# A change to a kernel

A Trainium2 kernel in Tile. Each change is traced through the code before it is run; then its result is given, and at the end why.

## The inputs

From the reference program:

~~~python
D_MODEL = 2048
BATCH = 1
SEQ = 256
DEPTH = 1
N_MEM = 256
N_MIXERS = 2
EXPAND = 2
INNER = EXPAND * D_MODEL
XA_HEADS = 4
XA_WIDTH = INNER // 4
XA_DIM = XA_WIDTH // XA_HEADS
MIX_WIDTH = INNER - XA_WIDTH
DN_HEAD_DIM = 128
DN_V_HEADS = MIX_WIDTH // DN_HEAD_DIM
DN_QK_HEADS = DN_V_HEADS // 2
DN_QK_WIDTH = DN_QK_HEADS * DN_HEAD_DIM
DN_CONV = 4
DN_CHUNK = 64
DN_MIX_COLS = 2 * DN_QK_WIDTH + MIX_WIDTH + 2 * DN_V_HEADS
DN_PROJ = DN_MIX_COLS + XA_WIDTH + INNER
SB_HEAD_DIM = 128
SB_HEADS = MIX_WIDTH // SB_HEAD_DIM
SB_BLOCK = 128
SB_MIX_COLS = 3 * MIX_WIDTH
SB_PROJ = SB_MIX_COLS + XA_WIDTH + INNER
EPS = 1e-6
kernel_name = "hybrid_deltanet_stickbreaking_memxattn"
_drawn_inputs = setup_inputs
def setup_inputs(seed: int = 0) -> dict:
    key = jax.random.key(seed)
    ks = jax.random.split(key, 20)
    f32 = jnp.float32
    n_dn = (DEPTH + N_MIXERS - 1) // N_MIXERS
    n_sb = DEPTH // N_MIXERS
    def dense(k, shape, fan_in):
        return jax.random.normal(k, shape, f32) * fan_in ** -0.5
    def gain(k, shape):
        return 1.0 + 0.02 * jax.random.normal(k, shape, f32)
    dt = jnp.exp(jax.random.uniform(ks[10], (n_dn, DN_V_HEADS), f32,
                                    minval=math.log(1e-3), maxval=math.log(1e-1)))
    return {
        "x": jax.random.normal(ks[0], (BATCH, SEQ, D_MODEL), f32),
        "mem": jax.random.normal(ks[1], (BATCH, N_MEM, D_MODEL), f32),
        "norm_g": gain(ks[2], (DEPTH, D_MODEL)),
        "mem_norm_g": gain(ks[3], (D_MODEL,)),
        "mem_w_kv": dense(ks[4], (DEPTH, D_MODEL, 2 * XA_WIDTH), D_MODEL),
        "xa_q_norm_g": gain(ks[5], (DEPTH, XA_DIM)),
        "xa_k_norm_g": gain(ks[6], (DEPTH, XA_DIM)),
        "w_out": dense(ks[7], (DEPTH, INNER, D_MODEL), INNER),
        "dn_w_in": dense(ks[8], (n_dn, D_MODEL, DN_PROJ), D_MODEL),
        "dn_conv_w": dense(ks[9], (n_dn, DN_CONV, 2 * DN_QK_WIDTH + MIX_WIDTH), DN_CONV),
        "dn_a_log": jnp.log(jax.random.uniform(ks[11], (n_dn, DN_V_HEADS), f32, minval=1.0, maxval=16.0)),
        "dn_dt_bias": dt + jnp.log(-jnp.expm1(-dt)),
        "dn_out_norm_g": gain(ks[12], (n_dn, DN_HEAD_DIM)),
        "sb_w_in": dense(ks[13], (n_sb, D_MODEL, SB_PROJ), D_MODEL),
        "sb_q_norm_g": gain(ks[14], (n_sb, SB_HEAD_DIM)),
        "sb_k_norm_g": gain(ks[15], (n_sb, SB_HEAD_DIM)),
    }
def setup_inputs(seed=0):
    import zlib
    import numpy as np
    out = dict(_drawn_inputs(seed))
    spreads = {}
    factors = {'norm_g': 3.636,
     'mem_norm_g': 8.0,
     'xa_q_norm_g': 8.0,
     'xa_k_norm_g': 8.0,
     'dn_out_norm_g': 6.763}
    for name, (base, spread) in spreads.items():
        noise = np.random.default_rng([zlib.crc32(name.encode()), seed]).standard_normal(out[name].shape)
        drawn = base * np.exp(spread * noise) if base else spread * noise
        out[name] = __import__('jax').numpy.asarray(drawn.astype(out[name].dtype))
    for name, factor in factors.items():
        out[name] = (out[name] * factor).astype(out[name].dtype)
    return out
~~~

## The kernel

This version passes the check below. Parts that the changes do not touch are left out, as marked.

~~~python
import heapq
from contextlib import ExitStack
import concourse.bass as bass
import concourse.tile as tile
from concourse import mybir
from concourse._compat import with_exitstack
F32 = mybir.dt.float32
F32R = mybir.dt.float32r
AF = mybir.ActivationFunctionType
ALU = mybir.AluOpType
AX = mybir.AxisListType
PSUM = bass.MemoryType.PSUM
DRAM = bass.MemoryType.DRAM
D_MODEL = 2048
SEQ = 256
N_MEM = 256
NKT = D_MODEL // 128
NPAIR = 12
NB = 2
C = 128
EPS = 1e-6
P_NG, P_MG, P_GQ, P_GK, P_GO, P_AL, P_DT, P_CW = 0, 16, 32, 34, 36, 37, 38, 40
N_PRM = P_CW + 48 * 4
K_ID, K_MU, K_ONE = 0, 128, 256
N_CST = 257
LOOK = 2
WARM = 7
XPACE = 3.0
HOP = 0.25
PINNED = 45.0
SLACK = 0.7
POLL = 0.3
CALM = 1.6
INV_CALM = 1.2
GATE_CALM = 1.6
LATE_DECAY = ("q", 3)
SPLIT = ("q", 9)
PLAN = [("V", 0), ("V", 1)] * 6 + [("V", 0)] * 2 + [("V", 1)] * 2
PLAN += [("K", 0)] * 8 + [("K", 1)] * 8 + [("ab", 0)]
def _tiles(*ts):
    for t in ts:
        PLAN.extend([t, t])
for _t in range(8):
    _tiles(("x", _t))
for _t in range(6):
    _tiles(("k", _t))
    PLAN.extend([("Z", 6 + _t // 3)] * (3, 3, 2, 4, 4, 0)[_t])
for _t in range(3):
    PLAN.extend([("Z", _t)] * 8)
for _t in range(NPAIR):
    _tiles(("q", _t), ("v", 2 * _t), ("v", 2 * _t + 1))
    if _t < 2:
# ... lines 53 to 57 left out
STREAM = [_k for _k in PLAN if _k[0] != "Z"] + [("z", _t) for _t in range(32) for _ in range(2)]
N_PLAIN = len(PLAN) - 64
@with_exitstack
def hybrid_kernel(ctx: ExitStack, tc: tile.TileContext, x, xT, memT, W, prm_d, cst_d, out):
    nc = tc.nc
    now, fin = [0.0], [0.0]
    def pin(ins):
        return tc.keep_in_program_order(ins) if PINNED is None or now[0] < PINNED else ins
    class Pinned:
        def __init__(self, eng):
            self.eng = eng
        def __getattr__(self, op):
            return lambda *a, **k: pin(getattr(self.eng, op)(*a, **k))
    te, sy = Pinned(nc.tensor), Pinned(nc.sync)
    class Engine:
        def __init__(self, eng, cost):
            self.eng, self.cost, self.end, self.table = eng, cost, 0.0, None
        def run(self, t, after=0.0):
            self.end = max(self.end, now[0], after) + t
            fin[0] = max(fin[0], self.end)
        def __getattr__(self, op):
            def call(*a, **k):
                self.run(self.cost(self, op, a, k))
                return pin(getattr(self.eng, op)(*a, **k))
            return call
    def width(ap):
        n = 1
        for d in ap.shape[1:]:
            n *= d
        return n
    def ve_cost(e, op, a, k):
        o_ = k.get("in_", k.get("out", a[0] if a else None))
        rate = 6.5 if op == "reciprocal" else 0.52 if op == "memset" else 1.04
        return 0.08 + width(o_) * rate / 1000.0 + 0.05 * (op == "scalar_tensor_tensor")
    def se_cost(e, op, a, k):
        t = 0.06 + width(a[0]) * 0.835 / 1000.0 + 0.1 * ("accum_out" in k)
        t += 0.09 * (not isinstance(k.get("scale", 1.0), float))
        if op == "activation" and a[2] in (AF.Exp, AF.Silu):
            t += 1.3 * (e.table != a[2])
            e.table = a[2]
        return t
    ve, se = Engine(nc.vector, ve_cost), Engine(nc.scalar, se_cost)
    po = Engine(nc.gpsimd, lambda e, op, a, k: 0.6)
    class Transfers:
        def dma_start(self, *a, **k):
            fin[0] = max(fin[0], now[0] + 3.0)
            return sy.dma_start(*a, **k)
    sd = Transfers()
    cp = ctx.enter_context(tc.tile_pool(name="cp", bufs=1))
    stp = ctx.enter_context(tc.tile_pool(name="stp", bufs=5))
    wp = ctx.enter_context(tc.tile_pool(name="wp", bufs=4))
    s2p = ctx.enter_context(tc.tile_pool(name="s2p", bufs=66))
    smp = ctx.enter_context(tc.tile_pool(name="smp", bufs=3))
    ps = ctx.enter_context(tc.tile_pool(name="ps", bufs=1, space=PSUM))
    dp = ctx.enter_context(tc.tile_pool(name="dp", bufs=1, space=DRAM))
    def S2(name, shape, dt=F32):
        return s2p.tile([128] + list(shape), dt, name=name, tag="s2")
    def SM(name, shape, bufs=3, dt=F32):
        n = 1
        for d in shape:
            n *= d
        if n > 128:
            return smp.tile([128] + list(shape), dt, name=name, tag="s1k", bufs=12)
        if n > 16:
            return smp.tile([128] + list(shape), dt, name=name, tag="s512", bufs=3)
        return smp.tile([128] + list(shape), dt, name=name, tag=name, bufs=bufs)
    PB = {"pa": 2, "m": 2, "tr": 1, "A": 2, "B": 1}
    idle = {tag: [0.0] * n for tag, n in PB.items()}
    held = {}
    def PS(tag, name):
        idle[tag].remove(min(idle[tag]))
        pt = ps.tile([128, 512], F32, name=name, tag=tag, bufs=PB[tag])
        held[id(pt)] = (tag, pt)
        return pt
    def spare(tag, n=1):
        return sum(t <= now[0] for t in idle[tag]) >= n
    def give(pt, t):
        idle[held.pop(id(pt))[0]].append(t)
    def bank(tag, name):
        yield from until(lambda: spare(tag))
        return PS(tag, name)
    heap = []
    nproc = [0]
    def mm(o_, lhsT, rhs, start, stop):
        n = width(rhs)
        if rhs.dtype == F32:
            now[0] += {32: 0.015, 64: 0.038}.get(rhs.shape[0], max(0.19, 4 * n / 2400.0))
        else:
            now[0] += max(0.092, n / 2400.0 + 0.017)
        te.matmul(o_, lhsT, rhs, start=start, stop=stop)
    def tr(o_, i_):
        now[0] += 0.093
        te.transpose(o_, i_, ident)
    def spawn(gen, delay=0.0):
        nproc[0] += 1
        heapq.heappush(heap, (now[0] + delay, nproc[0], gen))
    def step_side():
        while heap and heap[0][0] <= now[0]:
            _, _, g = heapq.heappop(heap)
            fin[0] = now[0]
            try:
                d = next(g)
                spawn(g, max(fin[0] - now[0], 0.0) + HOP if d is None else d)
            except StopIteration:
                pass
    def until(cond):
        while not cond():
            yield POLL
    def pe_soon():
        yield max(fin[0] - now[0], 0.0) + SLACK
    def hold(cond):
        t = now[0]
        while not cond():
            now[0] += 0.1
            step_side()
            assert now[0] < t + 60
    def calm(queued=CALM):
        while ve.end > now[0] + queued:
            yield ve.end - now[0] - queued
    cst = cp.tile([128, N_CST], F32, name="cst", tag="cst")
    prm = cp.tile([128, N_PRM], F32, name="prm", tag="prm")
    ident = cst[:, K_ID : K_ID + 128]
    ones = cst[:, K_ONE : K_ONE + 1]
    mhalf = cp.tile([128, 8], F32, name="mhalf", tag="mhalf")
    ve.memset(mhalf, -0.5)
    gqk = cp.tile([128, 2], F32, name="gqk", tag="gqk")
    warm = cp.tile([128, 512], mybir.dt.bfloat16, name="warm", tag="warm")
    ve.memset(warm, 0.0)
    wps = ps.tile([128, 512], F32, name="warm", tag="B", bufs=PB["B"])
    for _ in range(WARM):
        te.matmul(wps, warm[:, 0:128], warm, start=True, stop=True)
    now[0] = 4.0
    def rsqrt(o_, i_, n):
        po.tensor_tensor(out=o_, in0=i_, in1=mhalf[:, 0:n], op=ALU.pow)
    wpos, plain, zpos = [0], [0], {}
    ahead, raws = [], []
    free = [0.0] * 5
    dma = [0.0]
    def wraw():
        n = wpos[0]
        st = stp.tile([128, 1024], F32, name="st", tag="st")
        kind, t = PLAN[n]
        src, dst = st, st
        if kind == "Z":
            s4 = zpos.get(t, 0)
            zpos[t] = s4 + 1
            u = N_PLAIN + 8 * t
            data = W[u : u + 8].rearrange("(t f) p c -> f p t c", f=2)[s4 // 4][:, :, s4 % 4 * 256 : s4 % 4 * 256 + 256]
            src = st.rearrange("p (t k c) -> p k t c", t=4, k=2)
            dst = st.rearrange("p (t c) -> p t c", t=4)
        else:
            data = W[plain[0]]
            plain[0] += 1
            if kind == "ab":
                src = st.rearrange("p (k c) -> p k c", c=64)
        dma[0] = max(dma[0], free.pop(0)) + 1.46
        if n == 0:
            for a in range(2):
                w = slice(a * 512, (a + 1) * 512)
                sy.dma_start(dst[:, w], data[:, w])
        else:
            sy.dma_start(dst, data)
            if 2 * n < NKT:
                mem_load(2 * n)
        wpos[0] += 1
        raws.append((n, kind, st, src, dma[0] + 2.0))
    def first_loads():
        mst[0] = S2("mst", [512])
        for a in range(2):
            w = slice(a * 256, (a + 1) * 256)
            pin(nc.scalar.dma_start(mst[0][:, w], memT[0][:, w]))
            if a == 0:
                pin(nc.scalar.dma_start(prm[:, 0:P_CW], prm_d[:, 0:P_CW]))
    def wnext():
        while wpos[0] < len(PLAN) and free:
            wraw()
        n, kind, st, src, landed = raws.pop(0)
        wt = wp.tile([128, 2, 1024], F32R, name="wt", tag="wt")
        hi, lo = wt[:, 0, :], wt[:, 1, :]
        if kind == "Z":
            hi, lo = [h.rearrange("p (k t c) -> p k t c", k=2, t=4) for h in (hi, lo)]
        if kind == "ab":
            v = wt.rearrange("p a (k c) -> p (a k c)", c=64).rearrange("p (k a c) -> p k a c", a=2, c=64)
            hi, lo = v[:, :, 0, :], v[:, :, 1, :]
        parts = 2 if n == 0 else 1
        for a in range(parts):
            w = slice(a * 1024 // parts, (a + 1) * 1024 // parts)
            se.run(0.06 + 0.87 / parts, landed)
            pin(se.eng.copy(hi[:, w] if parts > 1 else hi, st[:, w] if parts > 1 else src))
            if parts > 1:
                mem_prep(a)
            ve.run(0.08 + 1.07 / parts, se.end)
            pin(ve.eng.tensor_tensor(out=lo[:, w] if parts > 1 else lo, in0=st[:, w] if parts > 1 else src,
                                 in1=hi[:, w] if parts > 1 else hi, op=ALU.subtract))
        free.append(ve.end)
        ahead.append((wt, ve.end))
    def wload():
        while (raws or wpos[0] < len(PLAN)) and len(ahead) <= LOOK:
            wnext()
        wt, t = ahead.pop(0)
        now[0] = max(now[0], t)
        return wt
    hs = [None] * NKT
    def proj_a(done, tag="pa"):
        hold(lambda: spare(tag))
        pt = PS(tag, "pa")
        for kt in range(NKT):
            if kt % 8 == 0:
                wt = wload()
            hold(lambda: hs[kt] is not None)
            c = slice(kt % 8 * 128, (kt % 8 + 1) * 128)
            mm(pt, wt[:, 0, c], hs[kt].rearrange("p a t -> p (a t)"), start=(kt == 0), stop=False)
            mm(pt[:, 256:512], wt[:, 1, c], hs[kt][:, 0, :], start=False, stop=(kt == NKT - 1))
            if kt == NKT - 1:
                done(pt)
            yield kt % 8 == 7
    def proj_ab(done):
        hold(lambda: spare("B"))
        pt = PS("B", "pab")
        wt = wload().rearrange("p a k -> p (a k)")
        for kt in range(NKT):
            hold(lambda: hs[kt] is not None)
            mm(pt, wt[:, kt * 128 : (kt + 1) * 128], hs[kt].rearrange("p a t -> p (a t)"), start=(kt == 0), stop=(kt == NKT - 1))
            if kt == NKT - 1:
                done(pt)
            yield kt == NKT - 1
    def halves(pt):
        raw = S2("raw", [2, 256])
        se.copy(raw.rearrange("p a t -> p (a t)"), pt)
        give(pt, se.end)
        yield
        ve.tensor_tensor(out=raw[:, 0, :], in0=raw[:, 0, :], in1=raw[:, 1, :], op=ALU.add)
        yield
        return raw[:, 0, :]
    def proj_b(steps, act, tag, done, before=None):
# ... lines 293 to 318 left out
    def mem_load(k0):
        mst[k0 // 2] = S2("mst", [512])
        dma[0] += 0.75
        sy.dma_start(mst[k0 // 2], memT[k0 // 4][:, k0 % 4 * 256 : k0 % 4 * 256 + 512])
# ... lines 323 to 336 left out
    def mem_piece(s):
        if not ahead:
            wnext()
            wnext()
        for kt in memq.pop(0) if memq else ():
            mem_prep(kt)
    def m_act(kt, r):
        return ms[kt][:, 0, r * 128 : (r + 1) * 128], ms[kt][:, 1, r * 128 : (r + 1) * 128]
    msq = []
    def mean_sq(sq, cols):
        pss = yield from bank("tr", "pss")
        for r in range(2):
            mm(pss[:, r : r + 1], sq[:, r * 128 : (r + 1) * 128], ones, start=True, stop=True)
        yield 0.2
        ve.tensor_scalar(out=cols, in0=pss[:, 0:2], scalar1=1.0 / D_MODEL, scalar2=EPS, op0=ALU.mult, op1=ALU.add)
        give(pss, ve.end)
    msm = cp.tile([128, 6], F32, name="msm", tag="msm")
    vm = [[None] * 2 for _ in range(2)]
    ready = set()
    def mem_stats():
        sy.dma_start(cst, cst_d)
        sy.dma_start(prm[:, P_CW:], prm_d[:, P_CW:])
        ve.tensor_tensor(out=gqk, in0=prm[:, P_GQ : P_GQ + 2], in1=prm[:, P_GK : P_GK + 2], op=ALU.mult)
        for a in range(1, 8):
            yield from until(lambda: len(msq) > a)
            yield
            ve.tensor_tensor(out=msq[0], in0=msq[0], in1=msq[a], op=ALU.add)
            yield from calm()
        ve.tensor_tensor(out=msq[0][:, 0:256], in0=msq[0][:, 0:256], in1=msq[0][:, 256:512], op=ALU.add)
        yield from pe_soon()
        yield from mean_sq(msq[0][:, 0:256], msm[:, 0:2])
        yield
        rsqrt(msm[:, 2:4], msm[:, 0:2], 2)
        ve.tensor_scalar(out=msm[:, 4:6], in0=msm[:, 0:2], scalar1=EPS, scalar2=None, op0=ALU.mult)
        ready.add("mem")
    def v_done(cb):
        def done(r, pt):
            def go():
                yield from until(lambda: "mem" in ready)
                vh, vl = S2("vmh", [512], F32R), S2("vml", [512], F32R)
                se.activation(vh, pt, AF.Copy, scale=msm[:, 2 + r : 3 + r])
                yield
                ve.scalar_tensor_tensor(out=vl, in0=pt, scalar=msm[:, 2 + r : 3 + r], in1=vh,
                                        op0=ALU.mult, op1=ALU.subtract)
                give(pt, ve.end)
                vm[r][cb] = (vh, vl)
            spawn(go())
        return done
    ssx = cp.tile([128, 4], F32, name="ssx", tag="ssx")
    def tok_prep():
        raw = []
        acc = S2("xacc", [512])
        for q in range(10):
            if q < 8:
                raw.append(S2("xraw", [512]))
                sy.dma_start(raw[q], xT[q // 2][:, q % 2 * 512 : q % 2 * 512 + 512])
            yield XPACE
            if q >= 2:
                sq = acc if q == 2 else S2("xsqk", [512])
                se.activation(sq, raw[q - 2], AF.Square)
                yield
                if q > 2:
                    ve.tensor_tensor(out=acc, in0=acc, in1=sq, op=ALU.add)
        ve.tensor_tensor(out=acc[:, 0:256], in0=acc[:, 0:256], in1=acc[:, 256:512], op=ALU.add)
        yield from pe_soon()
        yield from mean_sq(acc[:, 0:256], ssx[:, 2:4])
        yield
        rsqrt(ssx[:, 0:2], ssx[:, 2:4], 2)
        yield
        rbs = []
        for r in range(2):
            rb = SM("rbb", [128])
            ve.tensor_scalar(out=rb, in0=ident, scalar1=0.0, scalar2=ssx[:, r : r + 1], op0=ALU.mult, op1=ALU.add)
            rbs.append(rb)
        yield from pe_soon()
        rbp = yield from bank("m", "rbp")
        for r in range(2):
            mm(rbp[:, r * 128 : (r + 1) * 128], rbs[r], ident, start=True, stop=True)
        rbc = S2("rbc", [256])
        se.copy(rbc, rbp[:, 0:256])
        give(rbp, se.end)
        for q in range(8):
            new = []
            for k4 in range(2):
                kt = 2 * q + k4
                src = raw[q][:, k4 * 256 : (k4 + 1) * 256]
                hf = SM("hf", [256])
                ve.scalar_tensor_tensor(out=hf, in0=src, scalar=prm[:, P_NG + kt : P_NG + kt + 1], in1=rbc,
                                        op0=ALU.mult, op1=ALU.mult)
                new.append((kt, hf, S2("hkt", [2, 256], F32R)))
            yield
            for kt, hf, h in new:
                se.copy(h[:, 0, :], hf)
            yield
            for kt, hf, h in new:
                ve.tensor_tensor(out=h[:, 1, :], in0=hf, in1=h[:, 0, :], op=ALU.subtract)
                hs[kt] = h
    kT = [None] * 4
    def k_done(cb):
        ss = []
        kss = SM("kss", [12], 2)
        def done(r, pt):
            def go():
# ... lines 440 to 459 left out
                for r2 in range(2):
                    give(ss[r2], ve.end)
                yield from pe_soon()
                for hh in range(2):
                    sls = [kn[r2][:, hh * 256 : (hh + 1) * 256] for r2 in range(2)]
                    pk = yield from bank("m", "pk")
                    for r2 in range(2):
                        for dt in range(2):
                            tr(pk[:, dt * 256 + r2 * 128 : dt * 256 + (r2 + 1) * 128], sls[r2][:, dt * 128 : (dt + 1) * 128])
                    yield 0.3
                    kh, kl = S2("kTh", [2, 256], F32R), S2("kTl", [2, 256], F32R)
                    for dt in range(2):
                        se.activation(kh[:, dt, :], pk[:, dt * 256 : (dt + 1) * 256], AF.Copy, scale=gqk[:, dt : dt + 1])
                    yield
                    for dt in range(2):
                        ve.scalar_tensor_tensor(out=kl[:, dt, :], in0=pk[:, dt * 256 : (dt + 1) * 256],
                                                scalar=gqk[:, dt : dt + 1], in1=kh[:, dt, :],
                                                op0=ALU.mult, op1=ALU.subtract)
                    give(pk, ve.end)
                    yield
                    kT[2 * cb + hh] = (kh, kl)
            spawn(go())
        return done
    def small(name, shape):
        return cp.tile([128] + shape, F32, name=name, tag=name)
    gcc, bet = small("gcc", [NB, 24]), small("bet", [NB, 24])
    egc, ekd = small("egc", [24]), small("ekd", [24])
    dD, dT = [None] * NPAIR, [None] * NPAIR
    ra, rbeta = slice(0, 24), slice(32, 56)
    dgc = dp.tile([24, 256], F32, name="dgc", tag="dgc")
    dgl = dp.tile([1, 24], F32, name="dgl", tag="dgl")
    def gates(pt):
        abl = S2("abl", [256])
        yield 0.2
        ab = yield from halves(pt)
        se.copy(abl[0:64], ab[64:128])
        yield
        ve.tensor_tensor(out=ab[0:64], in0=ab[0:64], in1=abl[0:64], op=ALU.add)
        def G(name):
            return S2(name, [256])
        gx, gn, gu, gs, gp, gc2 = G("gx"), G("gn"), G("gu"), G("gs"), G("gp"), G("gc2")
        nA = SM("nA", [2], 1)
        yield
        ve.tensor_scalar(out=gx[ra], in0=ab[ra], scalar1=prm[ra, P_DT : P_DT + 1], scalar2=None, op0=ALU.add)
        ve.tensor_scalar(out=gn[rbeta], in0=ab[rbeta], scalar1=-1.0, scalar2=80.0, op0=ALU.mult, op1=ALU.min)
        ve.scalar_tensor_tensor(out=gn[ra], in0=gx[ra], scalar=-1.0, in1=gx[ra], op0=ALU.mult, op1=ALU.min)
        yield
        se.activation(nA[ra, 0:1], prm[ra, P_AL : P_AL + 1], AF.Exp)
        se.activation(gu[ra], gn[ra], AF.Exp)
        se.activation(gu[rbeta], gn[rbeta], AF.Exp)
        yield
        ve.tensor_scalar(out=nA[ra, 1:2], in0=nA[ra, 0:1], scalar1=-1.0, scalar2=None, op0=ALU.mult)
        ve.tensor_scalar(out=gs[ra], in0=gu[ra], scalar1=2.0, scalar2=None, op0=ALU.add)
        ve.tensor_scalar(out=gs[rbeta], in0=gu[rbeta], scalar1=1.0, scalar2=None, op0=ALU.add)
        ve.reciprocal(gn[ra], gs[ra])
        yield
        yield from calm(GATE_CALM)
        beta = G("beta")
        ve.reciprocal(beta[rbeta], gs[rbeta])
        yield
        yield from calm(GATE_CALM)
        ve.tensor_tensor(out=gs[ra], in0=gu[ra], in1=gn[ra], op=ALU.mult)
        ve.tensor_tensor(out=gn[ra], in0=gs[ra], in1=gs[ra], op=ALU.mult)
        ve.tensor_scalar(out=gp[ra], in0=gn[ra], scalar1=1.0 / 15, scalar2=None, op0=ALU.mult)
        for d in (13, 11, 9, 7, 5, 3):
            yield
            yield from calm(GATE_CALM)
            ve.scalar_tensor_tensor(out=gp[ra], in0=gp[ra], scalar=1.0 / d, in1=gn[ra], op0=ALU.add, op1=ALU.mult)
        ve.scalar_tensor_tensor(out=gp[ra], in0=gp[ra], scalar=1.0, in1=gs[ra], op0=ALU.add, op1=ALU.mult)
        yield
        yield from calm(GATE_CALM)
        ve.tensor_scalar(out=gx[ra], in0=gx[ra], scalar1=0.0, scalar2=None, op0=ALU.max)
        ve.scalar_tensor_tensor(out=gp[ra], in0=gp[ra], scalar=2.0, in1=gx[ra], op0=ALU.mult, op1=ALU.add)
        ve.tensor_scalar(out=gp[ra], in0=gp[ra], scalar1=nA[ra, 1:2], scalar2=None, op0=ALU.mult)
        cur, nxt = gp, gc2
        for s in (1, 2, 4, 8, 16, 32, 64):
            yield
            yield from calm(GATE_CALM)
            cv = cur[ra].rearrange("h (n c) -> h n c", n=NB)
            nv = nxt[ra].rearrange("h (n c) -> h n c", n=NB)
            ve.tensor_tensor(out=nv[:, :, s:C], in0=cv[:, :, s:C], in1=cv[:, :, 0 : C - s], op=ALU.add)
            ve.tensor_copy(nv[:, :, 0:s], cv[:, :, 0:s])
            cur, nxt = nxt, cur
        yield
        gcT = cur
        sd.dma_start(dgc, gcT[ra])
        sd.dma_start(dgl.rearrange("o h -> h o"), gcT[ra, C - 1 : C])
        yield
        glb = S2("glb", [24])
        sd.dma_start(glb, dgl.to_broadcast([128, 24]))
        yield from pe_soon()
        pc = []
        for _ in range(2):
            pc.append((yield from bank("m", "pc")))
        pcv = [t[:, 0:48].rearrange("p (n h) -> p n h", n=NB) for t in pc]
        for a, (src, rr) in enumerate(((gcT, ra), (beta, rbeta))):
            for b in range(NB):
                mm(pcv[a][:, b, :], src[rr, b * C : (b + 1) * C], cst[rr, K_ID + rr.start : K_ID + rr.stop],
# ... lines 558 to 573 left out
        def load(p):
            es[p] = S2("erow", [2, 256])
            sy.dma_start(es[p], dgc[2 * p : 2 * p + 2].unsqueeze(0).to_broadcast([128, 2, 256]))
# ... lines 577 to 599 left out
            def go():
                yield 0.2
                qh, ql, sq = xq[hd]
                qf = yield from halves(pt)
                se.copy(qh[:, dt, :], qf)
                se.activation(sq[:, dt, :], qf, AF.Square)
                yield
                ve.tensor_tensor(out=ql[:, dt, :], in0=qf, in1=qh[:, dt, :], op=ALU.subtract)
                if dt == 1:
                    yield from attend(hd, qh, ql, sq)
            spawn(go())
        return done
    def exact(o_, ahl, bhl, start, stop):
        mm(o_, ahl[0], bhl[0], start=start, stop=False)
        mm(o_, ahl[0], bhl[1], start=False, stop=False)
        mm(o_, ahl[1], bhl[0], start=False, stop=stop)
# ... lines 616 to 660 left out
        c0 = (hd % 2) * 256
# ... lines 662 to 676 left out
        se.activation(acc, raw, AF.Copy, scale=prm[:, w0 + 3 : w0 + 4])
# ... lines 678 to 685 left out
    KQ = [None] * NPAIR
    srk = small("srk", [NPAIR, NB])
    sN, sV, sR = small("sN", [NB, 24]), small("sV", [NB, 24]), small("sR", [24])
    N2 = [None] * NPAIR
    Y = [None] * NPAIR
    grams = set()
    def k_tile_done(p):
        def done(pt):
            KQ[p] = S2("kq", [2, 256])
            spawn(conv(pt, 12 + p, KQ[p][:, 0, :], f"k{p}"))
            spawn(gram(p), 1.0)
        return done
    def bh(t, p, b=None):
        return t[:, :, 2 * p : 2 * p + 2] if b is None else t[:, b, 2 * p : 2 * p + 2]
# ... lines 700 to 725 left out
        N2[p], dD[p] = d, None
# ... lines 727 to 729 left out
    dN = [dp.tile([24, 129 * C], F32, name=f"dN{g}", tag=f"dN{g}") for g in range(2)]
    dY = [dp.tile([96, 32, 32], F32, name=f"dY{g}", tag=f"dY{g}") for g in range(2)]
    dX = [dp.tile([96, 32, 32], F32, name=f"dX{g}", tag=f"dX{g}") for g in range(2)]
    def mat(t):
        return t[:, 0 : C * C].rearrange("s (r c) -> s r c", c=C)
    def diag(t):
        return (t.rearrange("s (k e) -> (s k) e", k=4)[:, 0 : 32 * C]
                .rearrange("p (r c) -> p r c", c=C)[:, :, 0:32])
    def inverse(g):
        yield from until(lambda: all(p in grams for p in range(6 * g, 6 * g + 6)))
        yield 0.5
        nn = [S2("inN", [16, 32])[0:96] for _ in range(2)]
        xt = [S2("inXT", [16, 32])[0:96] for _ in range(2)]
        for f in range(2):
            sd.dma_start(nn[f], diag(dN[g])[:, 16 * f : 16 * f + 16])
        for f in range(2):
            po.memset(xt[f], 0.0)
        yield
        for f in range(2):
            po.memset(xt[f].rearrange("s c r -> s (c r)")[:, 16 * f : 512 : 33], 1.0)
        yield
        for i in range(1, 32):
            yield from calm(INV_CALM)
            work = []
            for f in range(2):
                w, j0 = min(16, i - 16 * f), 16 * f
                if w > 0:
                    tm = S2("inT", [16 * 32])[0:96]
                    work.append((f, w, j0, tm[:, 0 : w * (i - j0)].rearrange("s (c j) -> s c j", c=w)))
            for f, w, j0, tv in work:
                ve.tensor_tensor(out=tv, in0=xt[f][:, 0:w, j0:i],
                                 in1=nn[i // 16][:, i % 16, j0:i].unsqueeze(1).to_broadcast([96, w, i - j0]), op=ALU.mult)
            for f, w, j0, tv in work:
                ve.tensor_reduce(out=xt[f][:, 0:w, i], in_=tv, axis=AX.X, op=ALU.add)
            if len(work) == 1:
                ve.run(0.25)
        yield
        xn = nn
        for f in range(2):
            for e in range(2):
                ve.tensor_copy(xn[e][:, :, 16 * f : 16 * f + 16], xt[f][:, :, 16 * e : 16 * e + 16].rearrange("s c r -> s r c"))
        yield
        for f in range(2):
            sd.dma_start(dY[g][:, 16 * f : 16 * f + 16], xt[f])
        for f in range(2):
            sd.dma_start(dX[g][:, 16 * f : 16 * f + 16], xn[f])
        yield
        nat = dX[g].rearrange("(s k) r c -> k r s c", k=4)
        tsp = dY[g].rearrange("(s k) r c -> k r s c", k=4)
        for q in range(3):
            xs = S2("XN", [8, 64])
            ys = [S2("Y", [4, C]) for _ in range(2)]
            for t in [xs] + ys:
                po.memset(t, 0.0)
            yield
            for e in range(2):
                for k, r0, c0 in ((0, 64 * e, 0), (1, 64 * e + 32, 32), (2, 96 - 64 * e, 0)):
                    sd.dma_start(xs[r0 : r0 + 32, 4 * e : 4 * e + 4, c0 : c0 + 32],
                                 nat[k][:, 8 * q + 4 * e : 8 * q + 4 * e + 4])
            for p2 in range(2):
                s0 = 8 * q + 4 * p2
                for k in range(4):
                    b = slice(32 * k, 32 * k + 32)
                    sd.dma_start(ys[p2][b, :, b], tsp[k][:, s0 : s0 + 4])
            yield
            yield from merge(6 * g + 2 * q, xs, ys)
    def merge(p0, xs, ys):
        n2 = [N2[p0 + e].rearrange("r b h c -> r (b h) c") for e in range(2)]
        ef = [(e, f) for e in range(2) for f in (0, 64)]
        def at(e, f):
            r = 64 * e if f == 0 else 96 - 64 * e
            return slice(r, r + 32)
        pm = yield from bank("m", "pm")
        a1, y12, x21 = [pm[:, w * 128 : w * 128 + 128].rearrange("r (s c) -> r s c", s=4) for w in range(3)]
        a = SM("Am", [4, 32])
        for s_ in range(4):
            for e, f in ef:
                mm(a1[at(e, f), s_, :], n2[e][f + 32 : f + 64, s_, f : f + 32], ys[e][f + 32 : f + 64, s_, f + 32 : f + 64],
                   start=True, stop=True)
        yield 0.2
        se.copy(a, a1)
        yield from pe_soon()
        for s_ in range(4):
            for e, f in ef:
                r = at(e, f)
                mm(y12[r, s_, :], xs[r, 4 * e + s_, 0:32], a[r, s_, :], start=True, stop=True)
            for e in range(2):
                r = at(e, 0)
                mm(x21[r, s_, :], a[r, s_, :], xs[r, 4 * e + s_, 0:32], start=True, stop=True)
        yield 0.2
        for e in range(2):
            se.copy(xs[64 * e + 32 : 64 * e + 64, 4 * e : 4 * e + 4, 0:32], x21[at(e, 0)])
        for e, f in ef:
            se.copy(ys[e][f : f + 32, :, f + 32 : f + 64], y12[at(e, f)])
        give(pm, se.end)
        yield from pe_soon()
        pm2 = yield from bank("m", "pm2")
        a2, yab = [pm2[:, w * 256 : w * 256 + 256].rearrange("r (s c) -> r s c", s=4) for w in range(2)]
        A2 = SM("A2", [4, 64])
        for s_ in range(4):
            for e in range(2):
                mm(a2[64 * e : 64 * e + 64, s_, :], n2[e][64:128, s_, 0:64], ys[e][64:128, s_, 64:128], start=True, stop=True)
        yield 0.2
        se.copy(A2, a2)
        yield from pe_soon()
        for s_ in range(4):
            for e in range(2):
                r = slice(64 * e, 64 * e + 64)
                mm(yab[r, s_, :], xs[r, 4 * e + s_, :], A2[r, s_, :], start=True, stop=True)
        yield 0.2
        for e in range(2):
            se.copy(ys[e][0:64, :, 64:128], yab[64 * e : 64 * e + 64])
        give(pm2, se.end)
        yield from pe_soon()
        for e in range(2):
            Y[p0 + e], N2[p0 + e] = ys[e].rearrange("r (b h) c -> r b h c", b=NB), None
    yhi, ylo = [None] * 16, [None] * 16
    zs = [None] * 8
    def x_act(kt, r):
        hold(lambda: hs[kt] is not None)
        return hs[kt][:, 0, r * 128 : (r + 1) * 128], hs[kt][:, 1, r * 128 : (r + 1) * 128]
    def z_done(cb):
        def done(r, pt):
            if r == 0:
                zs[cb] = [S2("zs", [512]) for _ in range(2)]
            spawn(silu(pt, cb, r), 0.2)
        return done
    def silu(pt, cb, r):
        se.activation(zs[cb][r], pt, AF.Silu)
        give(pt, se.end)
        yield
        ready.add(f"z{cb}{r}")
    yf = [None] * 16
    def split_y():
        for j in [12, 13, 14, 15] + list(range(NPAIR)):
            yield from until(lambda: yf[j] is not None)
            pt = yield from bank("m", "pyT")
            for h in range(2):
                for b in range(NB):
# ... lines 869 to 874 left out
            if j < 12:
                g = prm[:, P_GO : P_GO + 1]
                se.activation(hi, pt, AF.Copy, scale=g)
                yield
                ve.scalar_tensor_tensor(out=lof, in0=pt, scalar=g, in1=hi, op0=ALU.mult, op1=ALU.subtract)
            else:
                se.copy(hi, pt)
                yield
                ve.tensor_tensor(out=lof, in0=pt, in1=hi, op=ALU.subtract)
            give(pt, ve.end)
            ylo[j] = lo
            yield from pe_soon()
    def gate_xa(hd):
        cb = 6 + hd // 2
        yield from until(lambda: {f"z{cb}0", f"z{cb}1"} <= ready and xag[hd] is not None)
        xa = xag[hd]
        for r in range(2):
            ve.tensor_tensor(out=xa[:, r, :], in0=xa[:, r, :], in1=zs[cb][r][:, hd % 2 * 256 : hd % 2 * 256 + 256], op=ALU.mult)
        yield
        yf[12 + hd] = xa
    vps = [None] * NPAIR
    def q_done(p):
        def done(pt):
            spawn(conv(pt, p, KQ[p][:, 1, :], f"q{p}"))
        return done
    def v_tile_done(p, i):
        def done(pt):
            if i == 0:
                vps[p] = S2("vp", [2, 256])
            spawn(conv(pt, 24 + 2 * p + i, vps[p][:, i, :], f"v{p}{i}"))
            if i == 1:
                spawn(delta(p), 1.0)
        return done
    def delta(p):
# ... lines 909 to 926 left out
        for b in range(NB):
            for h in range(2):
                w = (2 * b + h) * C
                se.activation(vs[:, b, h, :], vt[:, w : w + C], AF.Copy, scale=sV[:, b, 2 * p + h : 2 * p + h + 1])
        give(vt, se.end)
        kch, kcl = SM("kch", [2, C], dt=F32R), SM("kcl", [2, C], dt=F32R)
        se.copy(kch, pkv[:, 0:4:2, :])
        km = SM("km", [2, C])
        ve.tensor_tensor(out=km, in0=pkv[:, 1:4:2, :], in1=cst[:, K_MU : K_MU + C].unsqueeze(1).to_broadcast([128, 2, C]),
                         op=ALU.mult)
        aT = S2("aT", [NB, 2, C])
        ve.tensor_tensor(out=aT, in0=km.unsqueeze(2).to_broadcast([128, NB, 2, C]), in1=dt, op=ALU.mult)
        yield
        ve.tensor_tensor(out=kcl, in0=pkv[:, 0:4:2, :], in1=kch, op=ALU.subtract)
        give(pk, ve.end)
        yield from pe_soon()
        A = yield from bank("A", "pU0")
        for h in range(2):
            mm(A[:, h * C : (h + 1) * C], y[:, 0, h, :], vs[:, 0, h, :], start=True, stop=True)
        yield 0.2
        u0s, u0 = SM("u0s", [2, C]), SM("u0", [2, C])
        ve.tensor_tensor(out=u0s, in0=A[:, 0:256].rearrange("j (h e) -> j h e", h=2),
                         in1=ekd[:, h2].unsqueeze(2).to_broadcast([128, 2, C]), op=ALU.mult)
        se.copy(u0.rearrange("j h e -> j (h e)"), A[:, 0:256])
        yield
        uh, ul = SM("uh", [2 * C], dt=F32R), SM("ul", [2 * C], dt=F32R)
        u0f = u0s.rearrange("j h e -> j (h e)")
        se.copy(uh, u0f)
        yield
        ve.tensor_tensor(out=ul, in0=u0f, in1=uh, op=ALU.subtract)
        yield from pe_soon()
        exact(A[:, 256:512], (kch[:, 0, :], kcl[:, 0, :]), (uh, ul), start=True, stop=True)
        B = yield from bank("B", "pO0")
        for h in range(2):
            mm(B[:, h * C : (h + 1) * C], aT[:, 0, h, :], u0[:, h, :], start=True, stop=True)
        yield 0.2
        for h in range(2):
            ve.scalar_tensor_tensor(out=vs[:, 1, h, :], in0=A[:, 256 + h * C : 256 + (h + 1) * C],
                                    scalar=sR[:, 2 * p + h : 2 * p + h + 1], in1=vs[:, 1, h, :], op0=ALU.mult, op1=ALU.add)
        give(A, ve.end)
        o = S2("o", [NB, 2, C])
        se.copy(o[:, 0].rearrange("c h e -> c (h e)"), B[:, 0:256])
        yield from pe_soon()
        for h in range(2):
            mm(B[:, 256 + h * C : 256 + (h + 1) * C], y[:, 1, h, :], vs[:, 1, h, :], start=True, stop=True)
        A = yield from bank("A", "pO1")
        exact(A[:, 256:512], (kch[:, 1, :], kcl[:, 1, :]), (uh, ul), start=True, stop=True)
        yield 0.2
        u1 = SM("u1", [2, C])
        se.copy(u1.rearrange("j h e -> j (h e)"), B[:, 256:512])
        give(B, se.end)
        oq = SM("oq", [2, C])
        for h in range(2):
            se.activation(oq[:, h, :], A[:, 256 + h * C : 256 + (h + 1) * C], AF.Copy, scale=egc[:, 2 * p + h : 2 * p + h + 1])
        yield from pe_soon()
        for h in range(2):
            mm(A[:, h * C : (h + 1) * C], aT[:, 1, h, :], u1[:, h, :], start=True, stop=True)
        pq = yield from bank("tr", "pqs")
        for b in range(NB):
            mm(pq[:, b : b + 1], q2[:, b * C : (b + 1) * C], ones, start=True, stop=True)
        yield 0.2
        ve.tensor_tensor(out=o[:, 1], in0=A[:, 0:256].rearrange("c (h e) -> c h e", h=2), in1=oq, op=ALU.add)
        give(A, ve.end)
        eq, e4 = SM("eq", [NB], 2), SM("e4", [3, NB, 2], 2)
        ve.tensor_scalar(out=eq, in0=pq[:, 0:NB], scalar1=EPS, scalar2=EPS * 128, op0=ALU.add, op1=ALU.mult)
        give(pq, ve.end)
        ready.add(f"d{p}")
        yield
        for b in range(NB):
            for h in range(2):
                junk = SM("ojunk", [C])
                se.activation(junk, o[:, b, h, :], AF.Square, accum_out=e4[:, 0, b, h : h + 1])
        yield
        cb, c0 = p // 2, p % 2 * 256
        yield from until(lambda: {f"z{cb}0", f"z{cb}1"} <= ready)
        ve.scalar_tensor_tensor(out=e4[:, 1], in0=e4[:, 0], scalar=1.0 / 128,
                                in1=eq.unsqueeze(2).to_broadcast([128, NB, 2]), op0=ALU.mult, op1=ALU.add)
# ... lines 1004 to 1006 left out
        for b in range(NB):
            for h in range(2):
                ve.scalar_tensor_tensor(out=o[:, b, h, :], in0=o[:, b, h, :], scalar=e4[:, 2, b, h : h + 1],
                                        in1=zs[cb][b][:, c0 + h * C : c0 + (h + 1) * C], op0=ALU.mult, op1=ALU.mult)
        yield
        yf[p] = o.rearrange("c b h e -> c b (h e)")
    order = []
    for j in [12, 13, 14, 15] + list(range(NPAIR)):
        order += [2 * j, 2 * j + 1]
    def y_act(kt, r):
        hold(lambda: ylo[kt // 2] is not None)
        return (yhi[kt // 2][:, kt % 2, r * 128 : (r + 1) * 128], ylo[kt // 2][:, kt % 2, r * 128 : (r + 1) * 128])
    def out_done(cb, res):
        def done(r, pt):
            def go():
                yield 0.2
                n = 2 if cb == 3 and r == 1 else 1
                for a in range(n):
                    w = slice(a * 512 // n, (a + 1) * 512 // n)
                    ve.tensor_tensor(out=res[r][:, w], in0=pt[:, w], in1=res[r][:, w], op=ALU.add)
                    sy.dma_start(out[r * 128 : (r + 1) * 128, cb * 512 + w.start : cb * 512 + w.stop], res[r][:, w])
                give(pt, ve.end)
            spawn(go())
        return done
    kts = list(range(NKT))
    def process(kind, t):
        if kind == "V":
            return proj_b(kts, m_act, "pa" if t else "A", v_done(t), mem_piece)
        if kind == "K":
            return proj_b(kts, m_act, "pa" if t else "A", k_done(t))
        if kind == "ab":
            return proj_ab(lambda pt: spawn(gates(pt)))
        if kind == "o":
            res = [S2("res", [512]) for _ in range(2)]
            for r in range(2):
                sy.dma_start(res[r], x[r * 128 : (r + 1) * 128, t * 512 : (t + 1) * 512])
            return proj_b(order, y_act, "A" if t % 2 else "pa", out_done(t, res))
        if kind == "v":
            return proj_a(v_tile_done(t // 2, t % 2))
        if kind == "Z":
            return proj_b(kts, x_act, "pa" if t in (1, 3, 4, 5) else "A", z_done(t))
        return proj_a({"x": xq_done, "k": k_tile_done, "q": q_done}[kind](t), "A" if kind == "x" and t < 2 else "pa")
    first_loads()
    spawn(mem_stats(), 8.0)
    spawn(tok_prep(), 8.0)
    spawn(inverse(0))
    spawn(inverse(1))
    for hd in range(4):
        spawn(gate_xa(hd))
    open_ = {}
    for key in PLAN:
        if key == SPLIT and key not in open_:
            spawn(split_y())
        if key == LATE_DECAY and key not in open_:
            spawn(decay(range(6, NPAIR), dT, False))
        if key not in open_:
            open_[key] = process(*key)
        for end in open_[key]:
            step_side()
            if end:
                break
    while heap:
        now[0] = max(now[0], heap[0][0])
        step_side()
    assert not heap
def kernel(x, mem, norm_g, mem_norm_g, mem_w_kv, xa_q_norm_g, xa_k_norm_g, w_out,
# ... lines 1073 to 1075 left out
    import concourse.bacc as _bacc
    import concourse.tile as _tile
    from concourse.bass_utils import run_bass_kernel_spmd as _run
    f = np.float32
    x2, m2 = np.asarray(x)[0], np.asarray(mem)[0]
    w_in, w_kv, w_o = np.asarray(dn_w_in)[0], np.asarray(mem_w_kv)[0], np.asarray(w_out)[0]
    def a_tiles(w):
        k, c = w.shape
        t = w.reshape(2, 8, 128, c // 128, 128)
        return t.transpose(3, 0, 2, 1, 4).reshape(-1, 128, 1024)
    def b_tiles(w, order):
        k, c = w.shape
        t = w.reshape(k // 256, 2, 128, c // 512, 512)[order]
        return t.transpose(3, 0, 2, 1, 4).reshape(-1, 128, 1024)
# ... lines 1090 to 1092 left out
    mix = {"q": a_tiles(w_in[:, 0:1536]), "k": a_tiles(w_in[:, 1536:3072]), "v": a_tiles(w_in[:, 3072:6144]),
           "x": a_tiles(w_in[:, 6192:7216]), "z": a_tiles(w_in[:, 7216:11312]),
           "V": b_tiles(w_kv[:, 1024:2048], list(range(8))), "K": b_tiles(w_kv[:, 0:1024], list(range(8))),
           "ab": ab.reshape(NKT, 128, 64).transpose(1, 0, 2).reshape(1, 128, 1024),
           "o": b_tiles(w_o, [12, 13, 14, 15] + list(range(NPAIR)))}
    halves = {"V": 8, "K": 8, "ab": 1, "o": 16}
    seen, seq = {}, []
# ... lines 1100 to 1103 left out
    W = np.ascontiguousarray(np.stack(seq))
    def tok_t(a):
        return np.ascontiguousarray(a.T.reshape(4, 4, 128, 256).transpose(0, 2, 1, 3).reshape(4, 128, 1024))
    def col(v):
        return np.asarray(v).reshape(-1, 128).T
    prm = np.zeros((128, N_PRM), f)
# ... lines 1110 to 1124 left out
    args = [nc.dram_tensor(n, a.shape, mybir.dt.from_np(a.dtype), kind="ExternalInput").ap() for n, a in arrays.items()]
    o = nc.dram_tensor("out_0_dram", (SEQ, D_MODEL), F32, kind="ExternalOutput").ap()
# ... lines 1127 to 1131 left out
~~~

## The check

Each version is built for the chip and then run in the instruction-level simulator with its race detector on. The run must end, and the outputs must be finite and agree with the reference within bounds. A version can fail by a data race, a semaphore race, a deadlock, NaN or inf, wrong values, a read of memory that it has not written, or a refusal by the build. The simulator fills memory that was never written with NaN and refuses most reads of bytes that still belong to an earlier tile. Tile gives a tile its slot at its first write; tiles of one tag take their slots in the order in which the code first writes them, while other ready work may be reordered; a deadlock over slots is found when the kernel is built. The race detector takes semaphore waits and drains, with what follows from them, as order. Queue order serves between TensorE's matmuls and transposes, except in the row-tile case below; on another engine it does not order a compute instruction's write after an earlier compute instruction's read, whatever the distance. It also counts as data races, when nothing orders them, two engines on one PSUM bank and 32-partition quadrant, reads included; two matmuls from different row tiles of one tiling mode into one bank and quadrant; and two Pool instructions in which different Q7 cores both read or both write the same 16 partitions, the cores being counted from each operand's start partition. A wait on an engine's compute instruction covers its earlier compute instructions. Most reads of SBUF or PSUM bytes last written under another tensor's name are refused, padding included.

## Change 1, to the kernel above

~~~diff
--- before.py
+++ after.py
@@ -24,13 +24,14 @@
 K_ID, K_MU, K_ONE = 0, 128, 256
 N_CST = 257
 LOOK = 2
-WARM = 7
+WARM = 8
 XPACE = 3.0
 HOP = 0.25
 PINNED = 45.0
 SLACK = 0.7
 POLL = 0.3
 CALM = 1.6
+LAND = 6.0
 INV_CALM = 1.2
 GATE_CALM = 1.6
 LATE_DECAY = ("q", 3)
@@ -106,7 +107,7 @@
     cp = ctx.enter_context(tc.tile_pool(name="cp", bufs=1))
     stp = ctx.enter_context(tc.tile_pool(name="stp", bufs=5))
     wp = ctx.enter_context(tc.tile_pool(name="wp", bufs=4))
-    s2p = ctx.enter_context(tc.tile_pool(name="s2p", bufs=66))
+    s2p = ctx.enter_context(tc.tile_pool(name="s2p", bufs=60))
     smp = ctx.enter_context(tc.tile_pool(name="smp", bufs=3))
     ps = ctx.enter_context(tc.tile_pool(name="ps", bufs=1, space=PSUM))
     dp = ctx.enter_context(tc.tile_pool(name="dp", bufs=1, space=DRAM))
@@ -117,7 +118,7 @@
         for d in shape:
             n *= d
         if n > 128:
-            return smp.tile([128] + list(shape), dt, name=name, tag="s1k", bufs=12)
+            return smp.tile([128] + list(shape), dt, name=name, tag="s1k", bufs=10)
         if n > 16:
             return smp.tile([128] + list(shape), dt, name=name, tag="s512", bufs=3)
         return smp.tile([128] + list(shape), dt, name=name, tag=name, bufs=bufs)
@@ -222,12 +223,11 @@
         wpos[0] += 1
         raws.append((n, kind, st, src, dma[0] + 2.0))
     def first_loads():
+        pin(nc.scalar.dma_start(prm[:, 0:P_CW], prm_d[:, 0:P_CW]))
         mst[0] = S2("mst", [512])
         for a in range(2):
             w = slice(a * 256, (a + 1) * 256)
             pin(nc.scalar.dma_start(mst[0][:, w], memT[0][:, w]))
-            if a == 0:
-                pin(nc.scalar.dma_start(prm[:, 0:P_CW], prm_d[:, 0:P_CW]))
     def wnext():
         while wpos[0] < len(PLAN) and free:
             wraw()
@@ -504,7 +504,7 @@
         ve.tensor_scalar(out=gn[rbeta], in0=ab[rbeta], scalar1=-1.0, scalar2=80.0, op0=ALU.mult, op1=ALU.min)
         ve.scalar_tensor_tensor(out=gn[ra], in0=gx[ra], scalar=-1.0, in1=gx[ra], op0=ALU.mult, op1=ALU.min)
         yield
-        se.activation(nA[ra, 0:1], prm[ra, P_AL : P_AL + 1], AF.Exp)
+        tc.keep_in_program_order(se.activation(nA[ra, 0:1], prm[ra, P_AL : P_AL + 1], AF.Exp))
         se.activation(gu[ra], gn[ra], AF.Exp)
         se.activation(gu[rbeta], gn[rbeta], AF.Exp)
         yield
@@ -774,75 +774,89 @@
         for f in range(2):
             sd.dma_start(dX[g][:, 16 * f : 16 * f + 16], xn[f])
         yield
+        yield from until(lambda: g == 0 or "y5" in ready)
         nat = dX[g].rearrange("(s k) r c -> k r s c", k=4)
         tsp = dY[g].rearrange("(s k) r c -> k r s c", k=4)
-        for q in range(3):
-            xs = S2("XN", [8, 64])
-            ys = [S2("Y", [4, C]) for _ in range(2)]
-            for t in [xs] + ys:
-                po.memset(t, 0.0)
-            yield
-            for e in range(2):
-                for k, r0, c0 in ((0, 64 * e, 0), (1, 64 * e + 32, 32), (2, 96 - 64 * e, 0)):
-                    sd.dma_start(xs[r0 : r0 + 32, 4 * e : 4 * e + 4, c0 : c0 + 32],
-                                 nat[k][:, 8 * q + 4 * e : 8 * q + 4 * e + 4])
-            for p2 in range(2):
-                s0 = 8 * q + 4 * p2
-                for k in range(4):
-                    b = slice(32 * k, 32 * k + 32)
-                    sd.dma_start(ys[p2][b, :, b], tsp[k][:, s0 : s0 + 4])
-            yield
-            yield from merge(6 * g + 2 * q, xs, ys)
-    def merge(p0, xs, ys):
-        n2 = [N2[p0 + e].rearrange("r b h c -> r (b h) c") for e in range(2)]
+        for k in range(4):
+            b = slice(32 * k, 32 * k + 32)
+            sd.dma_start(yall[b, :, b], tsp[k])
+        for e in range(2):
+            for k, r0, c0 in ((0, 64 * e, 0), (1, 64 * e + 32, 32), (2, 96 - 64 * e, 0)):
+                sd.dma_start(xall[r0 : r0 + 32, e, :, c0 : c0 + 32], nat[k][:, 12 * e : 12 * e + 12])
+        yield LAND
+        yield from merge(g)
+    yall = cp.tile([128, 24 * C], F32, name="Y", tag="Y").rearrange("r (s c) -> r s c", c=C)
+    xall = cp.tile([128, 24 * 64], F32, name="XN", tag="XN").rearrange("r (e s c) -> r e s c", e=2, c=64)
+    def blank():
+        for e in range(2):
+            po.memset(yall[:, 12 * e : 12 * e + 12, :], 0.0)
+            yield 5.0
+        po.memset(xall, 0.0)
+    def merge(g):
+        n2 = [[N2[6 * g + 3 * e + i].rearrange("r b h c -> r (b h) c") for i in range(3)] for e in range(2)]
         ef = [(e, f) for e in range(2) for f in (0, 64)]
+        def nt(e, s_):
+            return n2[e][s_ // 4][:, s_ % 4, :]
         def at(e, f):
             r = 64 * e if f == 0 else 96 - 64 * e
             return slice(r, r + 32)
-        pm = yield from bank("m", "pm")
-        a1, y12, x21 = [pm[:, w * 128 : w * 128 + 128].rearrange("r (s c) -> r s c", s=4) for w in range(3)]
-        a = SM("Am", [4, 32])
-        for s_ in range(4):
+        def banks(n):
+            yield from until(lambda: spare("m", n))
+            return [PS("m", "pm") for _ in range(n)]
+        def part(pt, c):
+            return pt[:, 0 : 12 * 32].rearrange("r (s c) -> r s c", c=c)
+        (pm,) = yield from banks(1)
+        a1, a = part(pm, 32), S2("Am", [12, 32])
+        for s_ in range(12):
             for e, f in ef:
-                mm(a1[at(e, f), s_, :], n2[e][f + 32 : f + 64, s_, f : f + 32], ys[e][f + 32 : f + 64, s_, f + 32 : f + 64],
+                mm(a1[at(e, f), s_, :], nt(e, s_)[f + 32 : f + 64, f : f + 32], yall[f + 32 : f + 64, 12 * e + s_, f + 32 : f + 64],
                    start=True, stop=True)
         yield 0.2
         se.copy(a, a1)
-        yield from pe_soon()
-        for s_ in range(4):
+        give(pm, se.end)
+        yield from pe_soon()
+        pms = yield from banks(2)
+        y12, x21 = [part(t, 32) for t in pms]
+        for s_ in range(12):
             for e, f in ef:
                 r = at(e, f)
-                mm(y12[r, s_, :], xs[r, 4 * e + s_, 0:32], a[r, s_, :], start=True, stop=True)
+                mm(y12[r, s_, :], xall[r, e, s_, 0:32], a[r, s_, :], start=True, stop=True)
             for e in range(2):
                 r = at(e, 0)
-                mm(x21[r, s_, :], a[r, s_, :], xs[r, 4 * e + s_, 0:32], start=True, stop=True)
+                mm(x21[r, s_, :], a[r, s_, :], xall[r, e, s_, 0:32], start=True, stop=True)
         yield 0.2
         for e in range(2):
-            se.copy(xs[64 * e + 32 : 64 * e + 64, 4 * e : 4 * e + 4, 0:32], x21[at(e, 0)])
+            se.copy(xall[64 * e + 32 : 64 * e + 64, e, :, 0:32], x21[at(e, 0)])
+        give(pms[1], se.end)
         for e, f in ef:
-            se.copy(ys[e][f : f + 32, :, f + 32 : f + 64], y12[at(e, f)])
-        give(pm, se.end)
-        yield from pe_soon()
-        pm2 = yield from bank("m", "pm2")
-        a2, yab = [pm2[:, w * 256 : w * 256 + 256].rearrange("r (s c) -> r s c", s=4) for w in range(2)]
-        A2 = SM("A2", [4, 64])
-        for s_ in range(4):
+            se.copy(yall[f : f + 32, 12 * e : 12 * e + 12, f + 32 : f + 64], y12[at(e, f)])
+        give(pms[0], se.end)
+        yield from pe_soon()
+        pms = yield from banks(2)
+        A2 = [S2("A2", [6, 64]) for _ in range(2)]
+        for s_ in range(12):
             for e in range(2):
-                mm(a2[64 * e : 64 * e + 64, s_, :], n2[e][64:128, s_, 0:64], ys[e][64:128, s_, 64:128], start=True, stop=True)
-        yield 0.2
-        se.copy(A2, a2)
-        yield from pe_soon()
-        for s_ in range(4):
+                mm(part(pms[s_ // 6], 64)[64 * e : 64 * e + 64, s_ % 6, :], nt(e, s_)[64:128, 0:64],
+                   yall[64:128, 12 * e + s_, 64:128], start=True, stop=True)
+        yield 0.2
+        for i in range(2):
+            se.copy(A2[i], part(pms[i], 64))
+            give(pms[i], se.end)
+        yield from pe_soon()
+        pms = yield from banks(2)
+        for s_ in range(12):
             for e in range(2):
                 r = slice(64 * e, 64 * e + 64)
-                mm(yab[r, s_, :], xs[r, 4 * e + s_, :], A2[r, s_, :], start=True, stop=True)
-        yield 0.2
-        for e in range(2):
-            se.copy(ys[e][0:64, :, 64:128], yab[64 * e : 64 * e + 64])
-        give(pm2, se.end)
-        yield from pe_soon()
-        for e in range(2):
-            Y[p0 + e], N2[p0 + e] = ys[e].rearrange("r (b h) c -> r b h c", b=NB), None
+                mm(part(pms[s_ // 6], 64)[r, s_ % 6, :], xall[r, e, s_, :], A2[s_ // 6][r, s_ % 6, :], start=True, stop=True)
+        yield 0.2
+        for i in range(2):
+            for e in range(2):
+                s0 = 12 * e + 6 * i
+                se.copy(yall[0:64, s0 : s0 + 6, 64:128], part(pms[i], 64)[64 * e : 64 * e + 64])
+            give(pms[i], se.end)
+        yield from pe_soon()
+        for p in range(6):
+            Y[6 * g + p], N2[6 * g + p] = yall[:, 4 * p : 4 * p + 4, :].rearrange("r (b h) c -> r b h c", b=NB), None
     yhi, ylo = [None] * 16, [None] * 16
     zs = [None] * 8
     def x_act(kt, r):
@@ -969,6 +983,7 @@
         yield from pe_soon()
         for h in range(2):
             mm(B[:, 256 + h * C : 256 + (h + 1) * C], y[:, 1, h, :], vs[:, 1, h, :], start=True, stop=True)
+        ready.add(f"y{p}")
         A = yield from bank("A", "pO1")
         exact(A[:, 256:512], (kch[:, 1, :], kcl[:, 1, :]), (uh, ul), start=True, stop=True)
         yield 0.2
@@ -1049,6 +1064,7 @@
     first_loads()
     spawn(mem_stats(), 8.0)
     spawn(tok_prep(), 8.0)
+    spawn(blank(), 100.0)
     spawn(inverse(0))
     spawn(inverse(1))
     for hd in range(4):
~~~

### Trace

1. The hunks, in order.
   - `WARM` goes from 7 to 8, and `LAND = 6.0` is new.
   - `s2p` goes from 66 to 60 slots. Tag `s1k` goes from 12 to 10.
   - `first_loads` issues the first `prm` columns before the two `mst` halves.
   - The `nA` Exp is kept in program order.
   - `inverse` waits for `"y5"` when g is 1, then fills two shared tiles `yall` and `xall` by DMA. `blank` zeroes them, and `merge(g)` handles 24 matrices at once with one or two `m` banks per stage.
   - `delta` adds `y{p}` to `ready`. `blank` is spawned at 100.

2. `WARM`: an eighth `te.matmul(wps, warm[:, 0:128], warm, ...)` repeats the same operands, bank and row tile, with `start=True`. It follows the others on TensorE and closes at once. `first_loads`: the destinations `prm[:, 0:P_CW]` and `mst[0]` are disjoint. Their readers get waits from Tile on these same tiles, so only arrival time changes.

3. Does the kept `nA` instruction change data? It reads `prm[ra, P_AL]`, column 37, inside `0:P_CW`, and writes `nA[ra, 0:1]`, whose reader comes later in the code. It fixes the order of an instruction that was already there, and both later Exps still depend on their own inputs. No new dependency runs backwards.

4. Space, in bytes per partition.
   - `yall` is 24·128·4 = 12288 and `xall` is 24·64·4 = 6144, so +18432. `s2p` gives back 6·2048 = 12288 and `s1k` gives back 2·1024 = 2048. Net growth is 4096.
   - After the change: `s2` 60·2048 = 122880, `stp` 5·4096 = 20480, `wp` 4·8192 = 32768, `s1k` 10240, `s512` 1536, the new pair 18432, the printed `cp` tiles about 4288, the printed small `smp` tags about 352.
   - The sum is about 210976 against about 212,800. About 2 KiB remains for small tiles in left-out lines. The printed lines fit; some risk stays.

5. Does 60 `s2` slots starve the build? Before, every pair's Y was an `s2` tile, and each group's merge also held an XN. Now Y and XN are outside the pool.
   - With both groups inverted, the old code held up to 12 Y. The new code holds at most the six N2 of group 1, kept until its merge ends, which is six fewer.
   - During a merge the pool holds `Am`, then two `A2`, where it held one XN and two fresh Y.
   - The full live set involves `conv`, `decay` and `attend`, partly left out, so it cannot be counted exactly. The printed difference matches the cut of six at that peak, though not at the group 0 merge.

6. Does `s1k` at 10 jam? One `delta` first-writes q2, kch, kcl, km, u0s, u0, uh, ul, u1, oq. `km` ends at `aT`, so at `ul` the live ones are q2, kch, kcl, u0s, u0, uh, ul: seven. The old `A2` no longer uses this tag. Two deltas both at their peak would need 14. Normal spacing is three projections, roughly 17 µs by the cost model, and `d{p}` is published for some left-out waiter. Nothing printed shows two peaks together.

7. Can `blank` run after the DMAs it must precede? It starts at 100 and its last memset is traced about 110. `inverse(0)` needs grams 0 to 5, hence the K tiles. Before those come 32 V/K loads at about 2.8 µs each and 16 x loads, which puts the k start near 140 and k5 later still. So the memsets are traced first, and Tile orders the DMAs behind them.

8. Which bytes of `yall` are read, and who wrote them? The diagonal blocks come from `yall[b, :, b]`, shape [32, 24, 32], equal to `tsp[k]`. Blocks `[f:f+32, f+32:f+64]` come from y12, and `[0:64, 64:128]` from yab. The rest stays zero from `blank`. Group 1 overwrites every nonzero block, so no group 0 value survives.

9. The same for `xall`, with s = 12.
   - e=0: k=0 at rows 0, k=1 at rows 32 columns 32, k=2 at rows 96.
   - e=1: rows 64, rows 96 columns 32, rows 32.
   - The stage reading `xall[r, e, s_, :]` uses rows 64e..64e+63. Lower left is x21 and upper right is zero. `nat[k][:, 12*e : 12*e + 12]` has shape [32, 12, 32] and matches. All are written.

10. Indexing: e=1, s_=11 gives `n2[1][2]`, pair 6g+5, matrix 3, and `yall` index 23. Y for p=5 takes 20..23. First (0, 0), middle (0, 5) to pair 1 matrix 1, and last all agree.

11. Row tiles in one bank and quadrant?
    - a1: quadrants 0 and 64 come from rows 32, quadrants 32 and 96 from rows 96, so one row tile per quadrant.
    - y12 and x21: input rows equal output rows, in two separate banks.
    - a2: all from rows 64. yab: rows 0 into 0..63 and rows 64 into 64..127.
    - A bank passed from a2 to yab is a new tile, which waits for the ScalarE copy that ends the old one. Each matmul has `start=True, stop=True`, so the bit clearing the Trainium skill describes for first matmuls loses no partial sum.
    - 12·32 and 6·64 are both 384 fp32, inside 512. x21 is read only at `at(e, 0)`, which is written. Closed.

12. Banks: `banks(2)` takes both `m` tiles only when both are idle, and each earlier `pm` is given back first. It holds none while waiting, so `gates` taking two one at a time cannot cross with it.

13. Does group 1 overwrite Y still needed? `y5` is added after the last `y[:, 1, h, :]` read of delta 5, so its reads are traced first and the DMAs wait for them. Deltas 0 to 4 were spawned earlier and request banks earlier. Their opening gate is left out, but overtaking is not shown. Deltas 6 and up need merge(1), which needs only delta 5, so there is no cycle. The added delay of some 25 µs is below the 60 µs limit in `hold`.

14. Weighing: no certain fault was met. The residual risks are slot pressure (D), space (H) and a delta order hidden in left-out lines (F). The riskiest new access is group 1's DMA into `yall`, closed by `until(lambda: g == 0 or "y5" in ready)` with Tile's tracking. The forecast is a pass.

Verdict before the run: it passes the check (chance of passing: 77 in 100).

### Result

The version passed the check. It also gave the right result on a Trainium2 chip.

## Why change 1 passed

A near version was refused by the build:

~~~text
ValueError: Not enough space for pool "smp" with 14.03125 kb per partition, max_allocated=0 in MemoryType.SB. There was 11.65625 kb per partition left
  Pool allocated at kernel.py:111
  line 1144, in kernel: hybrid_kernel(tc, *args, o)
~~~

From that version to this one:

~~~diff
--- before.py
+++ after.py
@@ -108,5 +108,5 @@
     stp = ctx.enter_context(tc.tile_pool(name="stp", bufs=5))
     wp = ctx.enter_context(tc.tile_pool(name="wp", bufs=4))
-    s2p = ctx.enter_context(tc.tile_pool(name="s2p", bufs=61))
+    s2p = ctx.enter_context(tc.tile_pool(name="s2p", bufs=60))
     smp = ctx.enter_context(tc.tile_pool(name="smp", bufs=3))
     ps = ctx.enter_context(tc.tile_pool(name="ps", bufs=1, space=PSUM))
@@ -119,5 +119,5 @@
             n *= d
         if n > 128:
-            return smp.tile([128] + list(shape), dt, name=name, tag="s1k", bufs=12)
+            return smp.tile([128] + list(shape), dt, name=name, tag="s1k", bufs=10)
         if n > 16:
             return smp.tile([128] + list(shape), dt, name=name, tag="s512", bufs=3)
~~~

Space is where this change could most easily break. The shared `yall` and `xall` add 12288 + 6144 = 18432 bytes per partition to `cp`. The line `s2p = ctx.enter_context(tc.tile_pool(name="s2p", bufs=60))` and `bufs=10` on tag `s1k` give back 12288 + 2048 = 14336 of them; the other 4096 come out of room that was free before.

The near version's message gives the account. With 61 and 12, `smp` wants 14.03125 KiB and 11.65625 KiB are left, 2.375 KiB short. One 2 KiB `s2` slot less leaves 13.65625 KiB. Two 1 KiB `s1k` slots less bring `smp` to 12.03125 KiB. It then fits with 1.625 KiB over. By the same arithmetic either cut alone is refused (not run). The rule comes from the message: a pool must fit in what earlier pools leave.

Reuse is the other risk. Group 1 refills tiles that group 0's deltas read as Y. `yield from until(lambda: g == 0 or "y5" in ready)` makes the code write those DMAs after `ready.add(f"y{p}")` for pair 5, which follows its last `y` read. Tile then orders the accesses it has traced. That deltas 0 to 4 were traced earlier rests partly on left-out lines of `delta`. `blank` supplies the zeros between blocks, and both groups overwrite every nonzero block.

The trace in hindsight. Step 4 decided it on space and step 13 on reuse. The printed sum of 210976 bytes is right; it leaves about 1,800, and the message puts the final room at 1664, so left-out small tiles take the difference.

Step 7 is false in "It starts at 100 and its last memset is traced about 110": `spawn` adds 100 to `now[0]` = 4.0, so the memsets come no earlier than 104, 109 and 114. Its conclusion stands; its 2.8 µs per load rests on the left-out `proj_b`.

Steps 5, 6 and 13 rested on left-out parts of `conv`, `decay`, `attend` and `delta`, and the 25 µs delay is a guess. The result settles slot pressure, space and delta order for this build.

To carry over. When per-iteration tiles become one long-lived shared tile, add the new bytes against every pool cut in the same change, and check that the refill is traced after the last read of the earlier contents.
